# A change to a kernel

A Trainium2 kernel in raw Bass for eight cores. Each change is traced through the code before it is run; then its result is given, and at the end why.

## The inputs

From the reference program:

~~~python
D_MODEL = 1024
BATCH = 8
SEQ = 2048
DEPTH = 1
DEC_BATCH = 128
DEC_SEQ = 1
PAST_LEN = 16384
PAGE_SIZE = 128
PLE_DIM = 256
D_FF = 2816
CHUNK = 128
A_GROUPS = 4
A_GROUP_DIM = 128
A_WIDTH = A_GROUPS * A_GROUP_DIM
B_HEADS = 4
B_DK = 128
B_DV = 256
B_KW = B_HEADS * B_DK
B_VW = B_HEADS * B_DV
GATE_RANK = 16
GATE_NORM = 16.0
GLA_BLOCK = 32
EPS = 1e-6
IN_SIZES = (A_WIDTH, A_WIDTH, B_KW, B_KW, B_VW, B_VW, GATE_RANK, D_MODEL, D_MODEL)
IN_COLS = sum(IN_SIZES)
IN_SPLITS = tuple(int(s) for s in np.cumsum(IN_SIZES)[:-1])
kernel_name = "hybrid_gmlp_gla_macaron_step"
def setup_inputs(seed: int = 0) -> dict:
    key = jax.random.key(seed)
    ks = iter(jax.random.split(key, 40))
    def nrm(shape, scale):
        return jax.random.normal(next(ks), shape, jnp.float32) * scale
    def gain(shape):
        return 1.0 + nrm(shape, 0.02)
    L = DEPTH
    return {
        "x_prompt": nrm((BATCH, SEQ, D_MODEL), 1.0),
        "x_sample": nrm((DEC_BATCH, DEC_SEQ, D_MODEL), 1.0),
        "p_prompt": nrm((L, BATCH, SEQ, PLE_DIM), 1.0),
        "p_sample": nrm((L, DEC_BATCH, DEC_SEQ, PLE_DIM), 1.0),
        "state_gla": nrm((L, DEC_BATCH, B_HEADS, B_DK, B_DV), 0.1),
        "g_ffn1": gain((L, D_MODEL)),
        "w_ffn1_in": nrm((L, D_MODEL, 2 * D_FF), D_MODEL ** -0.5),
        "w_ffn1_out": nrm((L, D_FF, D_MODEL), D_FF ** -0.5),
        "g_mix": gain((L, D_MODEL)),
        "w_in": nrm((L, D_MODEL, IN_COLS), D_MODEL ** -0.5),
        "ln_v_g": gain((L, A_WIDTH)),
        "ln_v_b": nrm((L, A_WIDTH), 0.02),
        "w_spatial": nrm((L, A_GROUPS, CHUNK, CHUNK), CHUNK ** -0.5),
        "b_spatial": 1.0 + nrm((L, A_GROUPS, CHUNK), 0.02),
        "w_gate_up": nrm((L, GATE_RANK, B_KW), GATE_RANK ** -0.5),
        "b_gate": nrm((L, B_KW), 0.02),
        "g_gla_out": gain((L, B_DV)),
        "w_proj_a": nrm((L, A_WIDTH, D_MODEL), A_WIDTH ** -0.5),
        "w_proj_b": nrm((L, B_VW, D_MODEL), B_VW ** -0.5),
        "w_out": nrm((L, D_MODEL, D_MODEL), D_MODEL ** -0.5),
        "g_ffn2": gain((L, D_MODEL)),
        "w_ffn2_in": nrm((L, D_MODEL, 2 * D_FF), D_MODEL ** -0.5),
        "w_ffn2_out": nrm((L, D_FF, D_MODEL), D_FF ** -0.5),
        "g_ple": gain((L, D_MODEL)),
        "w_ple_gate": nrm((L, D_MODEL, D_MODEL), D_MODEL ** -0.5),
        "w_ple": nrm((L, PLE_DIM, D_MODEL), PLE_DIM ** -0.5),
        "g_final": gain((D_MODEL,)),
    }
~~~

## The kernel

This version passes the check below. Parts that the changes do not touch are left out, as marked.

~~~python
import math
from contextlib import ExitStack
import numpy as np
import concourse.bass as bass
import concourse.mybir as mybir
from concourse.bass_utils import run_bass_kernel_spmd
F32 = mybir.dt.float32
BF16 = mybir.dt.bfloat16
AF = mybir.ActivationFunctionType
ALU = mybir.AluOpType
EPS = 1e-6
NCORES = 8
D = 1024
KC = 8
# ... lines 15 to 23 left out
SEGS = [[(0, 400), (400, 512)], [(0, 384), (384, 384), (768, 384)]]
# ... lines 25 to 28 left out
class Signal:
# ... lines 30 to 32 left out
    def inc(self, *key):
        self.value += self.step
        assert key not in self.values, key
        self.values[key] = self.value
        return self.sem, self.step
    def at(self, *key):
        if self.earlier is None:
            return self.sem, self.step
        return self.sem, self.earlier.get(key, self.step)
class Banks:
    def __init__(self, tiles):
        self.tiles, self.queue = tiles, list(range(len(tiles)))
        self.bank, self.free = {}, [None] * len(tiles)
    def take(self, *key, free, keep=False):
        i = self.queue.pop(0)
        if not keep:
            self.queue.append(i)
        before, self.free[i] = self.free[i], free
        self.bank[key] = i
        return self.tiles[i], before
    def drop(self, *key):
        self.queue.append(self.bank[key])
    def __call__(self, *key):
        return self.tiles[self.bank[key]]
class Slots:
    def __init__(self, tiles, loads, earlier, used_up):
        self.tiles, self.loads, self.earlier, self.used_up = tiles, loads, earlier, used_up
        self.held = [None] * len(tiles)
        self.slot, self.last, self.order = {}, {}, []
    def take(self, name):
        def end(i):
            if self.held[i] is None:
                return -1
            return self.used_up.get(self.last_use(self.held[i]), len(self.order)) if self.earlier else self.order.index(self.held[i])
        s = min(range(len(self.tiles)), key=end)
        before, self.held[s] = self.held[s], name
        self.slot[name] = s
        self.order.append(name)
        return self.tiles[s], self.loads[s], before
# ... lines 72 to 77 left out
    def used(self, name, key):
        self.last[name] = key
    def last_use(self, name):
        return self.earlier["last"][name] if self.earlier else ("none",)
class Ring:
    def __init__(self, tiles, earlier):
        self.tiles, self.earlier = tiles, earlier
        self.n, self.index, self.free = 0, {}, [None] * len(tiles)
    def take(self, key, free):
        i = self.n % len(self.tiles)
        self.n += 1
        before, self.free[i] = self.free[i], free
        self.index[key] = i
        return self.tiles[i], before
    def __call__(self, *key):
        return self.tiles[self.earlier[key] if self.earlier else 0]
def block_at(t, b):
    col = BLK0[t] + 128 * b
    for si, (c0, n) in enumerate(SEGS[t]):
# ... lines 97 to 100 left out
VA_EARLY = [(5,), (6, 7)]
def ln_blocks(t):
    return (["s"] if t == 0 else []) + list(range(NBLK[t]))
def prompt_cols(t, si):
    p0 = NS if (t, si) == (0, 0) else 0
    return p0, SEGS[t][si][1] - p0
def last(t):
    return len(SEGS[t]) - 1
def gate_b_segs(t, half):
    order = list(range(len(SEGS[t])))
    return order[::-1] if (t, half) == (0, 0) else order
def ffn_order(f, t, G):
    segs, rows = range(len(SEGS[t])), range(min(4, JH - 4 * G))
    if (f, t, G) == (1, 0, 0):
# ... lines 115 to 120 stand in the diff
STEPS_GB = ((0, 1), (1, 1), (0, 5), (1, 5))
STEPS_GA = ((0, 2), (1, 2), (0, 6), (1, 7))
def build(earlier):
    nc = bass.Bass("TRN2", target_bir_lowering=False)
    def din(name, shape):
        return nc.dram_tensor(name, list(shape), F32, kind="ExternalInput").ap()
    def dout(name, shape):
        return nc.dram_tensor(name, list(shape), F32, kind="ExternalOutput").ap()
    xT_d = din("xT", [D, NTOK])
    pT_d = din("pT", [256, NTOK])
    st_d = din("st", [NS, 4, 128, 256])
    cols_d = din("cols", [128, NCOLS])
    w1i_d = din("w_ffn1_in", [D, 2 * DFF])
    w1o_d = din("w_ffn1_out", [DFF, D])
# ... lines 135 to 153 left out
    st = ExitStack()
    tables = {}
    with st:
        def sb(name, shape, dt):
            return st.enter_context(nc.sbuf_tensor("s_" + name, list(shape), dt))
        def signal(name, step=1):
            s = Signal(st.enter_context(nc.semaphore(name)), step, earlier["signals"][name] if earlier else None)
            tables.setdefault("signals", {})[name] = s.values
            return s
# ... lines 163 to 204 left out
        rinv_t = [sb(f"rinv{i}", [128, 512], F32) for i in range(2)]
        sg_t = [sb(f"tsg{i}", [128, 512], F32) for i in range(4)]
        cum_t = [sb(f"cum{i}", [128, 512], F32) for i in range(2)]
# ... lines 208 to 232 left out
        onesf = cum_t[0][:, 0:128]
# ... lines 234 to 236 left out
        wsf = cum_t[1][:].rearrange("p (g t) -> p g t", g=4)
# ... lines 238 to 244 left out
        psum = [st.enter_context(nc.psum_tensor(f"ps{i}", [128, 512], F32)) for i in range(8)]
        filled = signal("filled")
        summed = signal("summed")
        squared = signal("squared")
        lnd = signal("lnd")
        rinvd = signal("rinvd")
# ... lines 251 to 255 left out
        decay = signal("decay")
# ... lines 257 to 264 left out
        sqsum = signal("sqsum")
        hd = signal("hd")
        xadd = signal("xadd")
        lnst = signal("lnst")
        vnd = signal("vnd")
        cvd = signal("cvd")
        vtd = signal("vtd")
        scand = signal("scand")
        mixed = signal("mixed")
        dgd = signal("dgd")
        mad = signal("mad")
        qkd = signal("qkd")
        masked = signal("masked")
        s_new = signal("s_new")
        s_fin = signal("s_fin")
        yod = signal("yod")
        ybd = signal("ybd")
# ... lines 282 to 287 stand in the diff
        xl = {(t, si, i): signal(f"xl{t}{si}{i}", 16) for t in range(NT) for si in range(len(SEGS[t])) for i in range(2)}
        pl = signal("pl", 16)
        head = [signal("head0", 16), signal("head1", 16)]
        ccols = signal("ccols", 16)
        const = {n: signal("c_" + n, 16) for n in ("lng", "lnb", "wsf", "bcol", "w00", "brow", "wgu", "bg", "wlr")}
        s0l = [signal(f"s0l{i}", 16) for i in range(4)]
        s0s = [signal(f"s0s{i}", 16) for i in range(4)]
        ys = {(t, si): signal(f"ys{t}{si}", 16) for t in range(NT) for si in range(len(SEGS[t]))}
        cvs = signal("cvs", 16)
        spo = signal("spo", 16)
        bank = Banks(psum)
        slots = Slots(ring, slot_loads, earlier["slots"] if earlier else None, earlier["signals"]["filled"] if earlier else {})
        sq_of = scratch("sq", sq_t)
        rinv_of = scratch("rinv", rinv_t)
        sg_of = scratch("sg", sg_t)
        osq_of = scratch("osq", sqb)
# ... lines 304 to 309 stand in the diff
        yv = yT_d.rearrange("(k p) n -> p k n", p=128)
        def wview(w_d, c0, ncols, kc=KC):
            return w_d.rearrange("(k p) n -> p k n", p=128)[:, 0:kc, c0:c0 + ncols]
        def pe_program(pe):
            late = []
            turn = [0]
            def attach(ins, event):
                if event is not None:
                    ins._wait_ge(*event)
# ... lines 319 to 325 stand in the diff
                ins._wait_ge(*squared.at(norm, t, si, c))
                ins.then_inc(*summed.inc(norm, t, si, c))
                if c == KC - 1:
                    bank.drop("st", norm, t, si)
            def stat_sum(norm, t, si):
                n = SEGS[t][si][1]
                ps, before = bank.take("st", norm, t, si, free=rinvd.at(norm, t, si))
                if before is not None:
                    pe.wait_ge(*before)
                ins = pe.matmul(ps[:, 0:n], ones_b[:], sq_of(norm, t, si, KC - 2)[:, 0:n], start=True, stop=False)
                ins._wait_ge(*sqsum.at(norm, t, si, KC - 2))
                ins.then_inc(*summed.inc(norm, t, si, KC - 2))
                ins = pe.matmul(ps[:, 0:n], ones_b[:], sq_of(norm, t, si, KC - 1)[:, 0:n], start=False, stop=True)
                ins._wait_ge(*squared.at(norm, t, si, KC - 1))
                ins.then_inc(*summed.inc(norm, t, si, KC - 1))
            def stat_later(groups, *key):
                late.append((turn[0] + groups, key))
            def tick():
                turn[0] += 1
                while late and late[0][0] <= turn[0]:
                    key = late.pop(0)[1]
                    if len(key) == 3:
                        stat_sum(*key)
                    else:
                        stat_feed(*key)
            def project(key, free, piece, off, rhs, nkc, n, norm=None):
                ps, before = bank.take(*key, free=free)
                if norm is not None and before is not None:
                    pe.wait_ge(*before)
                for k in range(nkc):
                    ins = pe.matmul(ps[:, 0:n], piece[:, k, off:off + 128], rhs[:, k, :], start=(k == 0), stop=(k == nkc - 1))
                    if norm is not None:
                        ins._wait_ge(*xnd.at(*norm, k))
                    elif k == 0:
                        attach(ins, before)
                ins.then_inc(*filled.inc(*key))
                tick()
            def ffn(f, t):
                norm = f"f{f}"
                for G in range(6):
# ... lines 366 to 389 left out
                    slots.used(pg, ("u", f, t, j, last(t)))
                    slots.used(pu, ("u", f, t, j, last(t)))
                after = "mix" if f == 1 else "ple"
                for half in range(2):
                    for si, (c0, n) in enumerate(SEGS[t]):
                        if half == 0:
                            pe.wait_ge(*hd.at(f, t, JH - 1, si))
                        for c in range(4 * half, 4 * half + 4):
                            key = ("o", f, t, c, si)
                            ps, before = bank.take(*key, free=xadd.at("f", f, t, c, si))
                            for i, (j0, nj) in enumerate(WO_PIECES):
                                name = ("wo", f, t, half, i)
                                if si == 0 and c == 4 * half:
                                    pe.wait_ge(*slots.loaded(name))
                                view = slots.view(name, nj, 512)
                                for jj in range(nj):
                                    j = j0 + jj
                                    ins = pe.matmul(ps[:, 0:n], view[:, jj, c % 4 * 128:c % 4 * 128 + 128], h_v(t, j)[:, c0:c0 + n], start=(j == 0), stop=(j == JH - 1))
                                    if j == 0:
                                        attach(ins, before)
                                slots.used(name, key)
# ... lines 411 to 416 stand in the diff
                m = NS if b == "s" else 128
                si, off, col = (0, 0, 0) if b == "s" else block_at(t, b)
                if b == 0:
                    pe.wait_ge(*slots.loaded(name))
                view = slots.view(name, KC, 512)
                ps, before = bank.take("vv", t, b, hv, free=(vta if hv else vtd).at(t, b))
                for k in range(KC):
                    ins = pe.matmul(ps[0:m, :], xn_v[t][si][:, k, off:off + m], view[:, k, :], start=(k == 0), stop=(k == KC - 1))
                    if k == 0:
                        attach(ins, before)
                ins.then_inc(*filled.inc("vv", t, b, hv))
                slots.used(name, ("vv", t, b, hv))
                tick()
            def lowrank(t, si):
                n = SEGS[t][si][1]
                ps, before = bank.take("lr", t, si, free=lr_copied.at(t, si))
                if before is not None:
# ... lines 434 to 439 left out
            def logits(t, si, hh):
                c0, n = SEGS[t][si]
                ps, before = bank.take("lg", t, si, hh, free=scand.at(t, si, hh))
                if before is not None:
# ... lines 444 to 453 left out
            def turn_k(t, b):
                si, off, col = (0, 0, 0) if b == "s" else block_at(t, b)
                m = NS if b == "s" else 128
                ps, before = bank.take("tr", t, b, free=kstd.at(t, b))
                if before is not None:
# ... lines 459 to 466 left out
            def scores(t, b):
                si, off, col = block_at(t, b)
                ps, before = bank.take("sc", t, b, free=masked.at(t, b))
# ... lines 470 to 474 left out
            def block_out(t, b):
# ... lines 476 to 479 left out
                for i in range(2):
                    ps, before = bank.take("ro", t, b, i, free=yod.at(t, b, i), keep=True)
                    if before is not None:
                        pe.wait_ge(*before)
                    outs.append(ps)
# ... lines 485 to 497 left out
            def block_state(t, b):
                outs = []
                for i in range(2):
                    ps, before = bank.take("sd", t, b, i, free=s_new.at(t, b, 2 * i + 1))
                    if before is not None:
                        pe.wait_ge(*before)
                    outs.append(ps)
# ... lines 505 to 509 left out
            def epi_sum(t, b):
                w = NS if b == "s" else 128
                ps, before = bank.take("rs", t, b, free=orms.at(t, b, "exp"))
                if before is not None:
# ... lines 514 to 520 left out
            def va_block(t, i):
# ... lines 522 to 528 left out
                ps, before = bank.take("va", t, b, free=gelu_v.at(t, b), keep=(i < len(VA_EARLY[t])))
# ... lines 530 to 536 left out
            def sample_step():
                n = step[0]
                step[0] += 1
                if n == 0:
                    ps, before = bank.take("ro", 0, "s", free=yod.at(0, "s"), keep=True)
                    if before is not None:
# ... lines 543 to 545 left out
                if n < NS:
                    outs = []
                    for i in range(2):
                        ps, before = bank.take("so", n, i, free=s0new.at(n, 2 * i + 1))
                        if before is not None:
                            pe.wait_ge(*before)
                        outs.append(ps)
# ... lines 553 to 569 left out
            def recurrence(t):
# ... lines 571 to 594 left out
                for b in range(NBLK[t]):
                    si = block_at(t, b)[0]
                    phase = seg_blocks(t, si).index(b) if si < last(t) else None
# ... lines 598 to 615 left out
                    elif b in VA_EARLY[t]:
# ... lines 617 to 630 left out
            def mixer(t):
# ... lines 632 to 655 left out
                for half in range(2):
                    name = ("w", t, "gb", half)
                    pe.wait_ge(*slots.loaded(name))
                    for si, (c0, n) in enumerate(segs):
                        for c in range(4 * half, 4 * half + 4):
# ... lines 661 to 667 left out
                for b in range(NBLK[t]):
                    ps, before = bank.take("sg", t, b, free=mixed.at(t, b))
# ... lines 670 to 676 left out
                if t == 0:
                    ps, before = bank.take("sg", 0, "s", free=mixed.at(0, "s", 3))
                    if before is not None:
# ... lines 680 to 686 left out
                for half in range(2):
                    pg = ("w", t, "ga", half)
                    pa = ("w", t, "pa")
                    pe.wait_ge(*slots.loaded(pg))
                    for si, (c0, n) in enumerate(segs):
                        for c in range(4 * half, 4 * half + 4):
                            project(("gate", "a", t, c, si), gated.at("a", t, c, si), slots.view(pg, KC, 512), c % 4 * 128, xn_v[t][si], KC, n)
                            if half == 0 and c == 0:
# ... lines 695 to 704 left out
                for half in range(2):
                    pg = ("w", t, "gbb", half)
                    pb = ("w", t, "pb", half)
                    pe.wait_ge(*slots.loaded(pg))
                    order = gate_b_segs(t, half)
                    for si in order:
                        c0, n = segs[si]
                        for c in range(4 * half, 4 * half + 4):
                            project(("gate", "b", t, c, si), gated.at("b", t, c, si), slots.view(pg, KC, 512), c % 4 * 128, xn_v[t][si], KC, n)
                            if half == 0 and c == 0:
# ... lines 715 to 717 left out
                            if si == order[0] and c == 4 * half:
# ... lines 719 to 722 left out
                for si, (c0, n) in enumerate(segs):
                    pe.wait_ge(*mad.at("b", t, KC - 1, si))
                    for c in range(KC):
                        name = ("w", t, "out", c // 4)
                        if si == 0 and c % 4 == 0:
                            pe.wait_ge(*slots.loaded(name))
                        stat_later(3, "f2", t, si, c)
                        project(("mo", t, c, si), xadd.at("m", t, c, si), slots.view(name, KC, 512), c % 4 * 128, ma[t][:, :, c0:c0 + n], KC, n)
                        slots.used(name, ("mo", t, c, si))
            def ple(t):
                pe.wait_ge(*pl.at(t))
                for si, (c0, n) in enumerate(SEGS[t]):
                    for c in range(KC):
                        pg, pp = ("w", t, "pg", c // 4), ("w", t, "pl")
                        if si == 0 and c % 4 == 0:
                            pe.wait_ge(*slots.loaded(pg))
                        first = ("ple", t, si) if c == 0 else None
                        project(("gate", "p", t, c, si), gated.at("p", t, c, si), slots.view(pg, KC, 512), c % 4 * 128, xn_v[t][si], KC, n, norm=first)
# ... lines 741 to 752 stand in the diff
                        slots.used(pg, ("gate", "p", t, c, si))
                        slots.used(pp, ("proj", "p", t, c, si))
            pe.wait_ge(*init.at("ones_b"))
            for c in range(KC):
                stat_feed("f1", 0, 0, c)
            for c in range(4):
                stat_feed("f1", 0, 1, c)
            for c in range(4, KC):
                stat_later(2, "f1", 0, 1, c)
            for t in range(NT):
                ffn(1, t)
                mixer(t)
                ffn(2, t)
                ple(t)
            while late:
                stat_feed(*late.pop(0)[1])
        def act_program(act):
            def sg_tile(key, free):
                tile, before = sg_of.take(key, free)
                if before is not None:
                    act.wait_ge(*before)
# ... lines 774 to 784 stand in the diff
                if norm == "f1":
                    ins._wait_ge(*xl[t, si, c // 4].at())
                elif norm == "fin":
                    ins._wait_ge(*pled.at("x", t, c, si))
                elif norm == "f2":
                    ins._wait_ge(*xadd.at("m", t, c, si))
                else:
                    ins._wait_ge(*xadd.at("f", 1 if norm == "mix" else 2, t, c, si))
                ins.then_inc(*squared.inc(norm, t, si, c))
            def prefetch_ln():
# ... lines 795 to 806 stand in the diff
                        act.wait_ge(*before)
                ins = act.activation(tile[:, 0:n], ps[:, 0:n], AF.Exp, scale=-0.5)
                ins._wait_ge(*lnd.at(norm, t, si))
                ins.then_inc(*rinvd.inc(norm, t, si))
            def ffn(f, t):
                norm = f"f{f}"
                if t > 0 and f == 1:
# ... lines 814 to 820 stand in the diff
                            j = 4 * G + jj
                            tile = sg_tile(("f", f, t, j, si), hd.at(f, t, j, si))
                            ins = act.activation(tile[:, 0:n], bank("g", f, t, j, si)[:, 0:n], AF.Silu)
                            ins._wait_ge(*filled.at("g", f, t, j, si))
                            ins.then_inc(*gated.inc("f", f, t, j, si))
                prefetch_ln()
                after = "mix" if f == 1 else "ple"
                for half in range(2):
# ... lines 829 to 834 stand in the diff
                for c, si in order:
                    n = SEGS[t][si][1]
                    tile = sg_tile((kind, t, c, si), free(c, si))
                    key = ("gb", t, c, si) if kind == "gb" else ("gate", kind, t, c, si)
                    ins = act.activation(tile[:, 0:n], bank(*key)[:, 0:n], func)
                    ins._wait_ge(*filled.at(*key))
                    ins.then_inc(*gated.inc(kind, t, c, si))
            def copy_lr(t, si):
                c0, n = SEGS[t][si]
                if t == 0 and si == 0:
                    act.wait_ge(*init.at("lrT"))
                ins = act.activation(lrT[0:16, c0:c0 + n], bank("lr", t, si)[0:16, 0:n], AF.Copy)
                ins._wait_ge(*filled.at("lr", t, si))
                ins.then_inc(*lr_copied.inc(t, si))
            def decay_log(t, si, hh):
# ... lines 850 to 853 left out
                ins.then_inc(*decay.inc("e", t, si, hh))
                ins = act.activation(ps[:, 0:n], ps[:, 0:n], AF.Ln, bias=1.0)
                ins._wait_ge(*decay.at("e", t, si, hh))
                ins.then_inc(*decay.inc("lp", t, si, hh))
                if t == 0 and si == 0:
                    ins = act.activation(aTs[:, hh * 16:(hh + 1) * 16], ps[:, 0:NS], AF.Exp, scale=-1.0 / 16.0)
                    ins._wait_ge(*decay.at("lp", t, si, hh))
                    ins.then_inc(*decay.inc("a", hh))
            def decay_exp(t, si, hh):
# ... lines 863 to 865 left out
                cum = cum_t[hh % 2]
                ins = act.activation(qd[t][:, hh, c0:c0 + n], cum[:, 0:n], AF.Exp, bias=-0.5 * math.log(128.0), scale=-1.0 / 16.0)
                ins._wait_ge(*scand.at(t, si, hh))
                ins.then_inc(*decay.inc("et", t, si, hh))
                ins = act.activation(kd[t][:, hh, c0:c0 + n], cum[:, 0:n], AF.Exp, scale=1.0 / 16.0)
                ins.then_inc(*decay.inc("ei", t, si, hh))
                ins = act.activation(alast[:, hh, b0:b0 + n // 128], cum[:, 127:n:128], AF.Exp, scale=-1.0 / 16.0)
                ins.then_inc(*decay.inc("al", t, si, hh))
# ... lines 874 to 890 left out
            def epi_squares(t, b):
                w = NS if b == "s" else 128
                tile, before = osq_of.take((t, b), filled.at("rs", t, b))
                if before is not None:
# ... lines 895 to 936 left out
            def recurrence(t):
                copy_lr(t, 0)
                rinv("mix", t, last(t))
# ... lines 940 to 955 left out
                for b in range(NBLK[t]):
                    si = block_at(t, b)[0]
                    phase = seg_blocks(t, si).index(b) if si < last(t) else None
# ... lines 959 to 981 left out
            def mixer(t):
# ... lines 983 to 1007 left out
                halves = [(c, si) for half in range(2) for si in range(len(segs)) for c in range(4 * half, 4 * half + 4)]
# ... lines 1009 to 1012 left out
                for c, si in halves:
                    gates("a", t, [(c, si)], AF.Sigmoid, lambda c, si: mad.at("a", t, c, si))
                    if t == 0 and (si, c) in STEPS_GA:
                        sample_step()
                if t == 0:
                    epi_rms(0, "s")
                order = [(c, si) for half in range(2) for si in gate_b_segs(t, half) for c in range(4 * half, 4 * half + 4)]
                gates("b", t, order, AF.Sigmoid, lambda c, si: mad.at("b", t, c, si))
                prefetch_ln()
                for si in range(len(segs)):
                    for c in range(KC):
                        square("f2", t, si, c)
                        if si > 0 and c == 1:
                            rinv("f2", t, si - 1)
            def ple(t):
# ... lines 1028 to 1047 stand in the diff
            act.wait_ge(*init.at("ones_b"))
            prefetch_ln()
            for si in range(len(SEGS[0])):
                for c in range(KC):
                    square("f1", 0, si, c)
                if si < last(0):
                    rinv("f1", 0, si)
            for t in range(NT):
                ffn(1, t)
                mixer(t)
                ffn(2, t)
                ple(t)
            rinv("fin", 1, last(1))
        def dve_program(dve):
            gain = {"f1": C_GFFN1, "mix": C_GMIX, "f2": C_GFFN2, "ple": C_GPLE}
            def normalise(norm, t, si, ks):
                n = SEGS[t][si][1]
                for k in ks:
                    ins = dve.scalar_tensor_tensor(xn_v[t][si][:, k, :], x_v[t][si][:, k, :], cols[:, gain[norm] + k:gain[norm] + k + 1], rinv_tile(norm, t, si)[:, 0:n], ALU.mult, ALU.mult)
                    if k == 0:
                        ins._wait_ge(*rinvd.at(norm, t, si))
                    ins.then_inc(*xnd.inc(norm, t, si, k))
            def add_square(norm, t, si, c):
                n = SEGS[t][si][1]
                acc, sq = sg_of("acc", norm, t, si)[:, 0:n], sq_of(norm, t, si, c)[:, 0:n]
                dve.wait_ge(*squared.at(norm, t, si, c))
                ins = dve.tensor_tensor(sq if c == KC - 2 else acc, acc, sq, ALU.add)
                if c > 1:
                    ins._wait_ge(*sqsum.at(norm, t, si, c - 1))
                ins.then_inc(*sqsum.inc(norm, t, si, c))
            def scale_y(t, si, ks):
                n = SEGS[t][si][1]
                x = x_v[t][si]
                for k in ks:
                    ins = dve.scalar_tensor_tensor(x[:, k, :], x[:, k, :], cols[:, C_GFIN + k:C_GFIN + k + 1], rinv_tile("fin", t, si)[:, 0:n], ALU.mult, ALU.mult)
                    if k == 0:
                        ins._wait_ge(*rinvd.at("fin", t, si))
                    ins.then_inc(*yd.inc(t, si, k))
            def ffn(f, t):
                norm = f"f{f}"
                if f == 1 and t == 0:
                    normalise(norm, 0, 0, range(KC))
                    normalise(norm, 0, 1, range(KC))
                if f == 1 and t == 1:
                    normalise(norm, 1, 1, range(KC))
                y_left = [(si, k) for si in range(2) for k in range(KC)] if (f, t) == (1, 1) else []
                for G in range(6):
                    for si, jj in ffn_order(f, t, G):
                            c0, n = SEGS[t][si]
                            j = 4 * G + jj
                            if (f, t, j) == (1, 1, 9) and si == 0:
                                dve.wait_ge(*ys[0, 0].at())
                                dve.wait_ge(*ys[0, 1].at())
                            if (f, t, j) == (2, 0, JH - 1) and si == 0:
                                dve.wait_ge(*cvs.at())
                            dve.wait_ge(*gated.at("f", f, t, j, si))
                            ins = dve.tensor_tensor(h_v(t, j)[:, c0:c0 + n], sg_of("f", f, t, j, si)[:, 0:n], bank("u", f, t, j, si)[:, 0:n], ALU.mult)
                            ins._wait_ge(*filled.at("u", f, t, j, si))
                            ins.then_inc(*hd.inc(f, t, j, si))
                            if G == 0 and si == 0 and j < 2 and (f, t) != (1, 0):
                                normalise(norm, t, last(t), range(4 * j, 4 * j + 4))
                            if y_left and (G, si) > (0, 0):
                                for y in y_left[0:2]:
# ... lines 1111 to 1117 stand in the diff
                            x = x_v[t][si][:, c, :]
# ... lines 1119 to 1127 stand in the diff
                if b == "s":
                    ins = dve.tensor_copy(vs_s[:, 0:512], bank("vv", t, b, 0)[0:NS, :])
                else:
                    if b >= 3:
                        dve.wait_ge(*filled.at("sd", t, b - 3))
                    ins = dve.tensor_copy(vt(t, b)[:, 0:512], bank("vv", t, b, 0)[:, :])
                ins._wait_ge(*filled.at("vv", t, b, 0))
                ins.then_inc(*vtd.inc(t, b))
            def scan(t, si, hh):
                p0, n = prompt_cols(t, si)
                if hh >= 2:
                    dve.wait_ge(*decay.at("al", t, si, hh - 2))
                elif si > 0:
                    dve.wait_ge(*decay.at("al", t, si - 1, hh + 2))
                elif t > 0:
                    dve.wait_ge(*decay.at("al", t - 1, last(t - 1), hh + 2))
# ... lines 1144 to 1146 left out
                if t == 0 and si == 0:
                    dve.wait_ge(*decay.at("a", hh))
                ins = dve.tensor_tensor_scan(cum_t[hh % 2][:, 0:n], starts[:, 0:n], bank("lg", t, si, hh)[:, p0:p0 + n], 0.0, ALU.mult, ALU.add)
                ins._wait_ge(*decay.at("lp", t, si, hh))
                ins.then_inc(*scand.inc(t, si, hh))
            def take_q(t, si, hh):
# ... lines 1153 to 1159 left out
                ins._wait_ge(*decay.at("et", t, si, hh))
                ins.then_inc(*qkd.inc("q", t, hh, si))
            def take_k(t, si, hh):
# ... lines 1163 to 1169 left out
                ins._wait_ge(*decay.at("ei", t, si, hh))
# ... lines 1171 to 1213 left out
            def sample_step():
# ... lines 1215 to 1219 left out
                if n == 0:
                    dve.wait_ge(*decay.at("a", 3))
# ... lines 1222 to 1230 left out
            def recurrence(t):
# ... lines 1232 to 1239 left out
                for hh in range(4):
                    take_q(t, 0, hh)
                    take_k(t, 0, hh)
                    normalise("mix", t, last(t), range(2 * hh, 2 * hh + 2))
# ... lines 1244 to 1249 left out
                for b in range(NBLK[t]):
                    si = block_at(t, b)[0]
                    phase = seg_blocks(t, si).index(b) if si < last(t) else None
# ... lines 1253 to 1277 left out
            def mixer(t):
# ... lines 1279 to 1287 left out
                for i, b in enumerate(blocks):
# ... lines 1289 to 1291 left out
                    elif t > 0:
# ... lines 1293 to 1325 left out
                left = [(part, i, b) for i, b in enumerate(blocks) for part in (centre, rescale)]
                for half in range(2):
                    for si, (c0, n) in enumerate(segs):
                        for c in range(4 * half, 4 * half + 4):
                            if left:
                                part, i, b = left.pop(0)
# ... lines 1332 to 1336 left out
                            if half == 0 and c == 0 and si == 0:
# ... lines 1338 to 1344 left out
                for part, i, b in left:
# ... lines 1346 to 1357 left out
                halves = [(c, si) for half in range(2) for si in range(len(segs)) for c in range(4 * half, 4 * half + 4)]
# ... lines 1359 to 1371 left out
                for c, si in [(c, si) for half in range(2) for si in gate_b_segs(t, half) for c in range(4 * half, 4 * half + 4)]:
# ... lines 1373 to 1375 left out
                    ins = dve.tensor_tensor(tile, tile, bank("proj", "b", t, c, si)[:, 0:n], ALU.mult)
                    ins._wait_ge(*filled.at("proj", "b", t, c, si))
                    ins.then_inc(*mad.inc("t", t, c, si))
                    ins = dve.tensor_tensor(ma[t][:, c, c0:c0 + n], tile, ma[t][:, c, c0:c0 + n], ALU.add)
                    ins._wait_ge(*mad.at("t", t, c, si))
                    ins.then_inc(*mad.inc("b", t, c, si))
                for si, (c0, n) in enumerate(segs):
                    for c in range(KC):
                        x = x_v[t][si][:, c, :]
                        ins = dve.tensor_tensor(x, bank("mo", t, c, si)[:, 0:n], x, ALU.add)
                        ins._wait_ge(*filled.at("mo", t, c, si))
                        ins.then_inc(*xadd.inc("m", t, c, si))
                        if si > 0 and 3 <= c < 7:
                            normalise("f2", t, si - 1, range(2 * c - 6, 2 * c - 4))
# ... lines 1390 to 1397 stand in the diff
                        ins = dve.tensor_tensor(tile, tile, bank("proj", "p", t, c, si)[:, 0:n], ALU.mult)
                        ins._wait_ge(*filled.at("proj", "p", t, c, si))
                        ins.then_inc(*pled.inc("t", t, c, si))
                        ins = dve.tensor_tensor(x, tile, x, ALU.add)
                        ins._wait_ge(*pled.at("t", t, c, si))
# ... lines 1403 to 1410 stand in the diff
            dve.memset(mv[:], 1.0).then_inc(*init.inc("mv"))
            dve.memset(starts[:], 1.0).then_inc(*init.inc("starts0"))
            ins = dve.memset(starts[:, 0:512:128], 0.0)
            ins._wait_ge(*init.at("starts0"))
            ins.then_inc(*init.inc("starts1"))
            dve.wait_ge(*ccols.at())
            for t in range(NT):
                ffn(1, t)
                if t == 0:
                    dve.wait_ge(*masks.at("idsmp"))
                    dve.wait_ge(*const["w00"].at())
                    dve.wait_ge(*const["bcol"].at())
                    for g in range(4):
                        dve.tensor_scalar(Dg[:, g, :], idsmp[:], w00[0:16, g:g + 1], None, ALU.mult).then_inc(*dgd.inc(g))
                mixer(t)
                ffn(2, t)
                ple(t)
            scale_y(1, last(1), range(KC))
        def pool_program(pool):
            def room(name):
                tile, landed, before = slots.take(name)
                if before is not None:
# ... lines 1433 to 1442 left out
            def first_group():
                pieces = [(("fg", 1, 0, 0), 0), (("fu", 1, 0, 0), DFF)]
                views = []
                for i, (name, c0) in enumerate(pieces):
                    tile, landed = room(name)
                    views.append((tile[:].rearrange("p (k n) -> p k n", k=KC), landed))
# ... lines 1449 to 1453 left out
            def ffn_rest(f, t):
# ... lines 1455 to 1458 left out
                pool.dma_start(out=view[:, :, 0:256], in_=wview(w, 2560, 256)).then_inc(*landed.inc("gate half", f, t))
                pool.dma_start(out=view[:, :, 256:512], in_=wview(w, DFF + 2560, 256)).then_inc(*landed.inc(("fl", f, t)))
                for half in range(2):
                    for i, (j0, nj) in enumerate(WO_PIECES):
                        load(("wo", f, t, half, i), wo[:, j0:j0 + nj, half * 512:half * 512 + 512], nj, 512)
# ... lines 1464 to 1496 left out
            def ple(t):
                if t == 0:
                    pool.wait_ge(*filled.at("ro", 0, "s", NS - 1))
                else:
                    pool.wait_ge(*filled.at("proj", "p", 0, KC - 1, last(0)))
# ... lines 1502 to 1506 left out
            for t in range(NT):
# ... lines 1508 to 1519 left out
                ple(t)
# ... lines 1521 to 1579 left out
        block = st.enter_context(nc.Block())
# ... lines 1581 to 1585 left out
        tables["slots"] = {"slot": slots.slot, "last": slots.last}
# ... lines 1587 to 1595 left out
def _prep_inputs(inp):
# ... lines 1597 to 1627 left out
    for i in range(NCORES):
# ... lines 1629 to 1634 left out
        m["st"] = np.ascontiguousarray(stg[sl], f)
        maps.append(m)
# ... lines 1637 to 1651 left out
~~~

## The check

Each version is built for the chip and then run in the instruction-level simulator with its race detector on. The run must end, and the outputs must be finite and agree with the reference within bounds. A version can fail by a data race, a semaphore race, a deadlock, NaN or inf, wrong values, a read of memory that it has not written, or a refusal by the build. The simulator fills memory that was never written with NaN and refuses most reads of bytes that still belong to an earlier tile. The race detector takes semaphore waits and drains, with what follows from them, as order. Queue order serves between TensorE's matmuls and transposes, except in the row-tile case below; on another engine it does not order a compute instruction's write after an earlier compute instruction's read, whatever the distance. It also counts as data races, when nothing orders them, two engines on one PSUM bank and 32-partition quadrant, reads included; two matmuls from different row tiles of one tiling mode into one bank and quadrant; and two Pool instructions in which different Q7 cores both read or both write the same 16 partitions, the cores being counted from each operand's start partition. A wait on an engine's compute instruction covers its earlier compute instructions. Most reads of SBUF or PSUM bytes last written under another tensor's name are refused, padding included.

## Change 1, to the kernel above

~~~diff
--- before.py
+++ after.py
@@ -115,6 +115,16 @@
         return [(si, jj) for half in (0, 2) for si in segs for jj in (half, half + 1)]
     return [(si, jj) for si in segs for jj in rows]
 ADDED = ("mix", "ple")
+def added(norm, t, si):
+    return norm in ADDED or (norm, t, si) == ("f1", 1, 0)
+def early_chunk(f, t, half, si, c):
+    return 4 * si + c if (f, t, half) == (2, 0, 0) else None
+def next_squares(t, si, c):
+    if t > 0:
+        return []
+    if si == 0:
+        return [(1, 2 * c - 12), (1, 2 * c - 11)] if c >= 6 else []
+    return ([(1, 4 + c // 2)] if c % 2 else []) + [(2, c)]
 WO_PIECES = [(0, 8), (8, 8), (16, 6)]
 STEPS_VA = (3,)
 STEPS_U = ((0, 0), (1, 0))
@@ -282,6 +292,7 @@
         kmd = signal("kmd")
         s0new = signal("s0new")
         pled = signal("pled")
+        parkd = signal("parkd")
         yd = signal("yd")
         masks = signal("masks")
         slot_loads = [signal(f"slot{i}", 16) for i in range(NSLOT)]
@@ -304,6 +315,8 @@
         def rinv_tile(norm, t, si):
             if norm == "fin" and t == 0:
                 return sqb[si][:].bitcast(F32)
+            if (norm, t, si) == ("f1", 1, 0):
+                return cum_t[0]
             return rinv_of(norm, t, si)
         xv = xT_d.rearrange("(k p) n -> p k n", p=128)
         pv_ = pT_d.rearrange("(k p) n -> p k n", p=128)
@@ -319,7 +332,7 @@
             def stat_feed(norm, t, si, c):
                 n = SEGS[t][si][1]
                 if c == 0:
-                    ps, before = bank.take("st", norm, t, si, free=rinvd.at(norm, t, si), keep=True)
+                    ps, before = bank.take("st", norm, t, si, free=(parkd.at() if (norm, t, si) == ("fin", 0, 0) else rinvd.at(norm, t, si)), keep=True)
                     if before is not None:
                         pe.wait_ge(*before)
                 ins = pe.matmul(bank("st", norm, t, si)[:, 0:n], ones_b[:], sq_of(norm, t, si, c)[:, 0:n], start=(c == 0), stop=(c == KC - 1))
@@ -411,6 +424,8 @@
                             ins.then_inc(*filled.inc(*key))
                             if c == KC - 1:
                                 stat_later(3 if si == last(t) else 2, after, t, si)
+                            if early_chunk(f, t, half, si, c) == KC - 1:
+                                stat_later(2, "f1", 1, 0)
                             tick()
             def v_half(t, b, hv):
                 name = ("w", t, "v", hv)
@@ -741,12 +756,9 @@
                         if si == 0 and c == 0:
                             pe.wait_ge(*slots.loaded(pp))
                         if c > 0:
-                            stat_later(3, "fin", t, si, c - 1)
-                        if t == 0:
-                            stat_later(4, "f1", 1, si, c)
-                        if t == 0 and si == 1 and c >= 4:
-                            stat_later(4, "f1", 1, 2, 2 * c - 8)
-                            stat_later(4, "f1", 1, 2, 2 * c - 7)
+                            stat_later(4, "fin", t, si, c - 1)
+                        for key in next_squares(t, si, c):
+                            stat_later(4, "f1", 1, *key)
                         if c == KC - 1:
                             stat_later(4, "fin", t, si, c)
                         project(("proj", "p", t, c, si), pled.at("t", t, c, si), slots.view(pp, 2, 1024), c * 128, pTb[:, :, c0:c0 + n], 2, n)
@@ -774,11 +786,11 @@
                 return tile
             def square(norm, t, si, c):
                 n = SEGS[t][si][1]
-                if norm in ADDED and c == 0:
+                if added(norm, t, si) and c == 0:
                     tile = sg_tile(("acc", norm, t, si), sqsum.at(norm, t, si, KC - 2))
                 else:
-                    added = norm in ADDED and c < KC - 2
-                    tile, before = sq_of.take((norm, t, si, c), (sqsum if added else summed).at(norm, t, si, c))
+                    on_dve = added(norm, t, si) and c < KC - 2
+                    tile, before = sq_of.take((norm, t, si, c), (sqsum if on_dve else summed).at(norm, t, si, c))
                     if before is not None:
                         act.wait_ge(*before)
                 ins = act.activation(tile[:, 0:n], x_v[t][si][:, c, :], AF.Square, scale=1.0 / 32.0)
@@ -795,12 +807,16 @@
                 act.activation(dummy[0:1, 0:1], ones_b[0:1, 0:1], AF.Ln)
             def rinv(norm, t, si):
                 n = SEGS[t][si][1]
-                ps = bank("st", norm, t, si)
+                parked = (norm, t, si) == ("fin", 0, 0)
+                ps = rinv_tile(norm, t, si) if parked else bank("st", norm, t, si)
                 ins = act.activation(ps[:, 0:n], ps[:, 0:n], AF.Ln, bias=EPS)
-                ins._wait_ge(*summed.at(norm, t, si, KC - 1))
+                ins._wait_ge(*(parkd.at() if parked else summed.at(norm, t, si, KC - 1)))
                 ins.then_inc(*lnd.inc(norm, t, si))
                 if norm == "fin" and t == 0:
                     tile = rinv_tile(norm, t, si)
+                elif (norm, t, si) == ("f1", 1, 0):
+                    tile = rinv_tile(norm, t, si)
+                    act.wait_ge(*decay.at("al", 0, last(0), 2))
                 else:
                     tile, before = rinv_of.take((norm, t, si), yd.at(t, si, KC - 1) if norm == "fin" else xnd.at(norm, t, si, KC - 1))
                     if before is not None:
@@ -814,7 +830,8 @@
                     rinv("f1", t, 1)
                 rinv(norm, t, last(t))
                 if t > 0 and f == 1:
-                    rinv("fin", t - 1, last(t - 1))
+                    rinv("fin", t - 1, 0)
+                    rinv("fin", t - 1, 1)
                 for G in range(6):
                     for si, jj in ffn_order(f, t, G):
                             n = SEGS[t][si][1]
@@ -829,6 +846,11 @@
                     for si in range(len(SEGS[t])):
                         for c in range(4 * half, 4 * half + 4):
                             square(after, t, si, c)
+                            early = early_chunk(f, t, half, si, c)
+                            if early is not None:
+                                square("f1", 1, 0, early)
+                            if (f, t, half, si, c) == (2, 0, 1, 0, 6):
+                                rinv("f1", 1, 0)
                             if half == 1 and c == 4 and si > 0:
                                 rinv(after, t, si - 1)
             def gates(kind, t, order, func, free):
@@ -1028,20 +1050,13 @@
                 rinv("ple", t, last(t))
                 for si, (c0, n) in enumerate(SEGS[t]):
                     for c in range(KC):
-                        if si > 0 and c == 2:
-                            if t == 0:
-                                rinv("f1", 1, 0)
+                        if t > 0 and si > 0 and c == 2:
                             rinv("fin", t, si - 1)
                         gates("p", t, [(c, si)], AF.Sigmoid, lambda c, si: pled.at("x", t, c, si))
                         if c > 0:
                             square("fin", t, si, c - 1)
-                        if t == 0 and si == 0:
-                            square("f1", 1, 0, c)
-                        if t == 0 and si == 1:
-                            square("f1", 1, 1, c)
-                            if c >= 4:
-                                square("f1", 1, 2, 2 * c - 8)
-                                square("f1", 1, 2, 2 * c - 7)
+                        for key in next_squares(t, si, c):
+                            square("f1", 1, *key)
                     if si == last(t):
                         prefetch_ln()
                     square("fin", t, si, KC - 1)
@@ -1111,7 +1126,7 @@
                                     scale_y(0, y[0], [y[1]])
                                 y_left = y_left[2:]
                 after = "mix" if f == 1 else "ple"
-                left = None
+                left = []
                 for half in range(2):
                     for si, (c0, n) in enumerate(SEGS[t]):
                         for c in range(4 * half, 4 * half + 4):
@@ -1119,9 +1134,12 @@
                             ins = dve.scalar_tensor_tensor(x, bank("o", f, t, c, si)[:, 0:n], 0.5, x, ALU.mult, ALU.add)
                             ins._wait_ge(*filled.at("o", f, t, c, si))
                             ins.then_inc(*xadd.inc("f", f, t, c, si))
-                            if left:
-                                add_square(after, t, *left)
-                            left = (si, c) if 0 < c < KC - 1 else None
+                            for key in left:
+                                add_square(*key)
+                            left = [(after, t, si, c)] if 0 < c < KC - 1 else []
+                            early = early_chunk(f, t, half, si, c)
+                            if early is not None and 0 < early < KC - 1:
+                                left.append(("f1", 1, 0, early))
                             if half == 1 and si > 0 and c in (5, 6):
                                 normalise(after, t, si - 1, range(4 * (c - 5), 4 * (c - 5) + 4))
             def copy_v(t, b):
@@ -1390,8 +1408,8 @@
             def ple(t):
                 for si, (c0, n) in enumerate(SEGS[t]):
                     for c in range(KC):
-                        if si == 0 and 1 <= c <= 4:
-                            normalise("ple", t, last(t), range(2 * c - 2, 2 * c))
+                        if si == 0:
+                            normalise("ple", t, last(t), range(c, c + 1))
                         tile = sg_of("p", t, c, si)[:, 0:n]
                         x = x_v[t][si][:, c, :]
                         dve.wait_ge(*gated.at("p", t, c, si))
@@ -1403,8 +1421,14 @@
                         ins.then_inc(*pled.inc("x", t, c, si))
                         if t == 0 and si > 0 and 3 <= c < 7:
                             normalise("f1", 1, 0, range(2 * c - 6, 2 * c - 4))
-                        if t == 1 and si > 0 and 3 <= c < 7:
+                        if (t, si, c) == (0, 1, 2):
+                            ins = dve.tensor_copy(rinv_tile("fin", 0, 0)[:, 0:SEGS[0][0][1]], bank("st", "fin", 0, 0)[:, 0:SEGS[0][0][1]])
+                            ins._wait_ge(*summed.at("fin", 0, 0, KC - 1))
+                            ins.then_inc(*parkd.inc())
+                        if t == 1 and si > 0 and 3 <= c < 6:
                             scale_y(1, si - 1, range(2 * c - 6, 2 * c - 4))
+                        if t == 1 and si > 0 and c == (6 if si < last(t) else 7):
+                            scale_y(1, si - 1, range(6, 8))
             dve.memset(ones_b[:], 1.0).then_inc(*init.inc("ones_b"))
             dve.memset(onesf, 1.0).then_inc(*init.inc("onesf"))
             dve.memset(lrT[:], 1.0).then_inc(*init.inc("lrT"))
~~~

### Trace

1. Hunks in order.
- Helpers `added`, `early_chunk`, `next_squares`.
- A semaphore `parkd`, step 1.
- `rinv_tile("f1",1,0)` becomes `cum_t[0]`.
- `stat_feed` frees the bank of fin(0,0) by `parkd`.
- PE `ffn` queues `stat_sum("f1",1,0)`.
- PE `ple` moves delays to 4 and reorders the f1 feeds.
- ACT `square` uses an `sg` accumulator for f1(1,0).
- ACT `rinv` gains a parked case (`sqb[0]`) and a `cum_t[0]` case.
- ACT `ffn(1,1)` does both fin(0,·).
- ACT `ffn(2,0)` squares f1(1,0) and runs its `rinv`.
- ACT `ple` follows `next_squares`.
- DVE `ffn` keeps a list `left`.
- DVE `ple` spreads the normalise, copies the parked bank and re-spaces `scale_y`.

2. Are all chunks covered exactly once? `early_chunk` at (2,0), half 0 gives si 0: 0..3 and si 1: 4..7. `next_squares` at si 0 gives c=6: (1,0),(1,1) and c=7: (1,2),(1,3). At si 1, odd c gives (1,4),(1,5),(1,6),(1,7), and every c gives (2,c). Segments 0, 1 and 2 each get 0..7. The `assert key not in self.values` is not tripped. `square` now names its local `on_dve`, so the function `added` is not shadowed.

3. DVE chain for f1(1,0). `left` appends early only for `0 < early < KC - 1`, so 1..6. Early 3 (si 0, c=3) is summed after xadd (si 1, c=0); early 4 is appended there although `left` was reset to `[]`; early 6 (si 1, c=2) is summed after xadd (si 1, c=3). Each `add_square` waits `squared` for its chunk, which covers the older ACT write of the accumulator, and, if c > 1, `sqsum` of c-1. Chunk 6 goes into its `sq` tile. The chain is whole.

4. Accumulators against the `sg` ring of four. Takes in ffn(2,0) after the last gate are acc ple(0,0), acc f1(1,0) and acc ple(0,1): three consecutive slots. The first ple gate takes the fourth; the second waits `sqsum` of ple(0,0,6), the third that of f1(1,0,6), the fourth that of ple(0,1,6). All are produced by the DVE inside ffn(2,0), so no later gate is needed.

5. PE sum of f1(1,0). `stat_later(2, "f1", 1, 0)` comes at half 0, si 1, c=3 with turn T; that group ticks to T+1 and the next (half 1, si 0, c=4) to T+2, where the sum is issued. It needs `sqsum` 6 and `squared` 7, both from half 0. Chunks 6 and 7 of the `sq` ring are released by `summed`. Could ACT be stuck on them before PE reaches c=4? The o-matmuls do not wait for squares, and the xadds up to c=4 come before any DVE wait on a square that ACT could still owe. With a tiny ring of 4, ple(0,0,5) would wait `summed` f1 6, which is then available. The ring length is in left-out lines, but no printed path closes a cycle. ACT's `rinv("f1",1,0)` at half 1, c=6 comes after that sum is reachable.

6. `cum_t[0]` as an output. Writers are the DVE's memset of `onesf` at the start and DVE `scan` for hh 0 and 2; the last printed reader is ACT `decay_exp`, ending with "al". The new `act.wait_ge(*decay.at("al", 0, last(0), 2))` orders the Exp after those reads on the same queue, and ACT waited `scand` before them. The DVE normalise in ple(0) waits `rinvd`. The next writer is `scan(1,0,0)`, which waits only an older "al" for this tile. Is it after the normalise reads on its own engine? `xnd(f1,1,0,7)` is waited by PE before the ffn(1,1) products, whose `filled` the DVE awaits in `hd`. That chain orders the write. Width 384 fits 512. Other uses of `cum_t[0]` in left-out mixer lines cannot be judged.

7. Parked bank. Feeds of fin(0,0) 6 and 7, queued before proj (0,7), fire after gate (1,1). The bank is then dropped to the tail. Kept then is f1(1,1), so seven are queued. Takes that follow are proj 1, gate 2, st f1(1,2), proj 2, gate 3, st fin(0,1), proj 3: the seventh gets the parked bank and attaches `parkd` at 1. The DVE copy comes at si 1, c=2, after pled for c=2, which needs only proj 2. It waits `summed` 7, already issued. No cycle, and PSUM access is ordered both ways: read after `summed`, PE write after `parkd`. An fp32 VectorE read from PSUM into SBUF is legal.

8. Is `sqb[0]` free for the DVE copy? PE read it in `epi_sum` and ACT wrote it in `epi_squares`, both in the mixer; the DVE has since waited ple `filled` and `gated`, and a wait on an engine's compute instruction covers its earlier compute instructions. ACT then runs Ln in place after `parkd` and Exp in place after `lnd`. `scale_y(0,0,…)` waits `rinvd` at k=0. Fine.

9. Start of ffn(1,1). ACT first waits `summed(f1,1,1,7)`, queued before proj (1,7) with delay 4: proj 7, then three ffn products, then the feed. Three banks are kept (f1 11, f1 12, fin 01), leaving five in rotation; the third product reuses about the bank of proj 6, freed by pled. Its inputs need `xnd(f1,1,0)`, which DVE ple(0) produces at c 3..6 from the early `rinvd`. It closes, since ACT's gates of `ffn(1, 1)` are not needed for these three.

10. Order of squares in ple(0). PE queues fin c-1, next squares, then fin 7 at the end. ACT issues the same order. Iteration c's feeds fire after gate c+2, whose bank needs at most gate c or so. At most three squares occur per iteration against four before, so ring pressure falls. All delays being 4 keeps `late` sorted behind the single ple entry of 3.

11. The ple normalise now starts at c=0: ACT does `rinv("ple", t, last(t))` before any gate, and PE sums after proj (0,0), needing no gate. Eight single chunks cover 0..7 before si 1. For t=1, `scale_y` covers 0..5 at c 3..5, then 6,7 at c=6 or 7. The two-tile rinv ring then runs ple 11, ple 12, fin 10, fin 11 with `xnd` releases met in si 0, and fin 12 on `yd(1,0,7)`, met in si 2 (or si 1, c=6).

12. Data for the early squares: `ins._wait_ge(*xl[t, si, c // 4].at())` orders them after the load. When that load is issued, and what it waits for, is left out; a load held until ffn(2,0) ends would hang. Nothing printed says so.

13. Weighing: no printed line yields a race, cycle or wrong sum. The riskiest new access is the Exp into `cum_t[0]`, closed before it by the "al" wait and after it by `rinvd` and the `xnd` to `filled` chain. The residue is the unseen x load and unseen scratch uses. The forecast is a pass.

Verdict before the run: it passes the check (chance of passing: 77 in 100).

### Result

The version passed the check.

## Why change 1 passed

A near version deadlocked:

~~~text
DeadlockException: Deadlock detected!
simulate(): machine quiescent with 13 timeline(s) still parked — deadlock:
  Core 0: ACT waits for PE, PE waits for ACT.
  Core 0: ACT is stuck at I-10444 (EventSemaphore, just before kernel.py:796): summed (Sem101) is 69 and must be >= 70. PE I-4151 (Matmult, kernel.py:338) would add 1, but comes 9 instructions after I-4142, where PE is stuck; 64 more instructions would add to it.
  Core 0: PE is stuck at I-4142 (EventSemaphore, just before kernel.py:369): rinvd (Sem104) is 9 and must be >= 10. ACT I-10451 (Activation, kernel.py:824) would add 1, but comes 7 instructions after I-10444, where ACT is stuck; 15 more instructions would add to it.
[cut]
~~~

From that version to this one:

~~~diff
--- before.py
+++ after.py
@@ -125,5 +125,5 @@
     if si == 0:
         return [(1, 2 * c - 12), (1, 2 * c - 11)] if c >= 6 else []
-    return ([(1, 4 + c)] if c < 4 else []) + [(2, c)]
+    return ([(1, 4 + c // 2)] if c % 2 else []) + [(2, c)]
 WO_PIECES = [(0, 8), (8, 8), (16, 6)]
 STEPS_VA = (3,)
~~~

The tightest place is the hand-over from `ple(0)` to `ffn(1, 1)`. ACT squares into a short ring whose tiles PE's feeds release, and it runs `rinv("f1", t, 1)` only after those squares. The rule comes from the code: `take` pops the queue's head, and `stat_feed` drops a kept bank at chunk 7.

In the near version `[(1, 4 + c)] if c < 4` queues chunk 7 of f1(1,1) at c=3, so its feed follows gate 5. The drop puts that bank sixth of six: proj 5, gate 6, proj 6, gate 7, proj 7, then the first product of `ffn(1, 1)`. Its `before` is `rinvd` of f1(1,1), the tenth increment. The feed of fin(0,1) chunk 5 comes only after that product. It is the seventieth `summed`: 50 through fin(0,0), then 8 of f1(1,1), 6 of f1(1,2), 6 of fin(0,1). ACT needs it for a ring tile before it can reach the Exp. The message shows both: `rinvd` 9 of 10, `summed` 69 of 70, and I-4151 exactly eight matmuls and a feed past I-4142.

`[(1, 4 + c // 2)] if c % 2` moves chunk 7 to c=7. Its feed follows the third product, so the bank is still kept and the first three products reuse those of proj 5, gate 6 and proj 6. Their ticks issue the feeds that ACT needs.

The trace in hindsight. The forecast was right. Step 9 decided it: with f1(1,1), f1(1,2) and fin(0,1) kept, five banks rotate and the chunk-7 feed follows three products, which recounts correctly. It did not test ACT's wait for a square tile, the other half of the near version's cycle.

Step 10 is false in "At most three squares occur per iteration against four before": c=7 issues four in either segment (si 1: fin 6, (1,7), (2,7), fin 7), against five before at si 1. Step 11 misplaces two releases of the `rinv` ring: fin(1,0) waits `xnd` of ple(1,1), which is met already in `ffn(2, 1)`, and `yd(1,0,7)` is met at si 1, c=6, not in si 2. Both come earlier than the step says, so its conclusion stands.

Steps 5, 6 and 12 left open the ring length, other uses of `cum_t[0]` and the time of the x load. The pass settles in the simulator that none of these fails; on a chip, not run.

To carry over. When a change re-times the feeds of a kept PSUM bank, recount where its drop puts it in the queue, which product takes it next, and whether the engine that must free it is still waiting for a feed issued behind that product.
